# A change to a kernel

A Trainium2 kernel in raw Bass. Each change is traced through the code before it is run; then its result is given, and at the end why.

## The inputs

From the reference program:

~~~python
D_MODEL = 1024
BATCH = 1
SEQ = 512
DEPTH = 1
D_RNN = D_MODEL
N_LRU_BLOCKS = 16
LRU_BLOCK = D_RNN // N_LRU_BLOCKS
CONV_WIDTH = 4
LRU_C = 8.0
N_HEADS = 16
HEAD_DIM = 64
N_KV_GROUPS = 4
HEADS_PER_GROUP = N_HEADS // N_KV_GROUPS
D_ATTN = N_HEADS * HEAD_DIM
D_KV = N_KV_GROUPS * HEAD_DIM
CMP_LEN = 32
CMP_STRIDE = 16
CMP_HIDDEN = 256
SEL_LEN = 64
SEL_TOPK = 16
WINDOW = 512
Q_BLOCK = 64
FORCE_SCORE = 1e4
R_SEL = SEL_LEN // CMP_STRIDE
R_CMP = CMP_LEN // CMP_STRIDE
ALIBI_MAX_BIAS = 8.0
D_FF = 2816
D_PLE = 256
NORM_EPS = 1e-6
_IN_SIZES = (D_RNN, D_RNN, D_ATTN, D_KV, D_KV, D_KV, D_KV, D_KV, D_KV, 3 * N_HEADS, D_MODEL, D_MODEL)
D_IN = sum(_IN_SIZES)
IN_SPLITS = tuple(int(c) for c in np.cumsum(_IN_SIZES)[:-1])
DEPTH_2 = 2
CTX_LEN = 256
GRID_W = 64
N_HEADS_2 = 8
N_KV_HEADS = 2
GQA = N_HEADS_2 // N_KV_HEADS
ATTN_WIDTH = N_HEADS_2 * HEAD_DIM
KV_WIDTH = N_KV_HEADS * HEAD_DIM
WINDOW_2 = 128
ATTN_BLOCK = 128
ATTN_SCALE = HEAD_DIM ** -0.5
CHUNK = 128
def setup_inputs(seed=0):
    out = dict(first_inputs(seed))
    for name, value in second_inputs(seed + 1).items():
        if name != "x":
            out[name + "_2"] = value
    return out
def setup_inputs(seed=0):
    import zlib
    import numpy as np
    out = dict(_drawn_inputs(seed))
    spreads = {}
    factors = {'lru_ba': 7.438,
     'lru_bx': 5.674,
     'cmp_pos_k': 26.358,
     'cmp_pos_v': 3.229,
     'ple_b_gate': 23.205,
     'attn_sink_2': 46.497,
     'gm_bs_2': 23.555,
     'b_rg_2': 5.25,
     'b_re_2': 15.719,
     'ctx_2': 3.009}
    for name, (base, spread) in spreads.items():
        noise = np.random.default_rng([zlib.crc32(name.encode()), seed]).standard_normal(out[name].shape)
        drawn = base * np.exp(spread * noise) if base else spread * noise
        out[name] = jnp.asarray(drawn.astype(out[name].dtype))
    for name, factor in factors.items():
        out[name] = (out[name] * factor).astype(out[name].dtype)
    return out
~~~

## The kernel

This version passes the check below. Parts that the changes do not touch are left out, as marked.

~~~python
from contextlib import ExitStack, contextmanager
import itertools
import numpy as np
import concourse.bass as bass
from concourse import mybir
P = 128
F32 = mybir.dt.float32
U32 = mybir.dt.uint32
ALU = mybir.AluOpType
ACT = mybir.ActivationFunctionType
AX = mybir.AxisListType.X
D = 1024
KT = D // P
S = 512
ST = S // P
# ... lines 16 to 18 left out
FF = 2816
FT = FF // P
# ... lines 21 to 29 left out
C = 256
T = S + C
TT = T // P
NL = 2
H2, KV2 = 8, 2
NEXP, NEG, EPG = 32, 4, 8
# ... lines 36 to 41 left out
class Signal:
    def __init__(self, sem):
        self.sem, self.base = sem, 0
    def wait(self, eng, n):
        eng.wait_ge(self.sem, n + self.base)
    def passed(self, n):
        self.base += n
class Ring:
# ... lines 50 to 54 left out
        self.chunks, self.loads, self.uses = chunks, 0, 0
# ... lines 56 to 69 left out
    def take(self, eng, words=None, n=None):
        if n is None:
            n = self.uses
            self.uses += 1
        eng.wait_ge(self.landed[n % self.SLOTS], 16 * (n // self.SLOTS + 1))
        return self.view(n, words)
    def used(self, sem, value, n=None):
        self.last_use[self.uses - 1 if n is None else n] = (sem, value)
# ... lines 78 to 82 left out
        def _(sp):
            for s in signals:
                sp.sem_inc(s.sem, 1)
# ... lines 86 to 96 left out
            def _(dve):
                c.nc.vector.memset(c.mean_w[:, :], 1.0 / D)
                if c.stat_count == 1:
                    c.nc.vector.memset(c.ones[:, :], 1.0)
                    c.nc.vector.memset(c.eps[:, :], EPS)
        yield
def project(nc, out, weights, rhs, tiles=KT):
    for k in range(tiles):
        last = nc.tensor.matmul(out, weights[:, k * P:(k + 1) * P], rhs(k), start=(k == 0), stop=(k == tiles - 1))
    return last
NORM_WIDTH = 256
def norm_and_start(c, ios):
    nc, ps, X, H = c.nc, c.ps, c.X, c.H
    squared, rooted, var_ready = c.ph[0], c.ph[2], c.sig("ln_var_ready")
    npiece = S // NORM_WIDTH
    cols = lambda i: slice(i * NORM_WIDTH, (i + 1) * NORM_WIDTH)
# ... lines 113 to 116 left out
            def _(sp):
                for i, landed in enumerate(c.x_landed):
                    sp.dma_start(X[:, :, cols(i)], ios["xT"].rearrange("(k p) t -> p k t", p=P)[:, :, cols(i)])\
                        .then_inc(landed, 16)
                for dst, src in c.const_loads:
                    sp.dma_start(dst, src).then_inc(c.consts_landed, 16)
                for landed in c.x_landed:
                    sp.wait_ge(landed, 16)
                c.ring.feed(sp, Ring.SLOTS)
            @block.scalar
            def _(act):
                nc.scalar.activation(c.stat[:, 0:1], c.ones, ACT.Square)
                for i in range(npiece):
                    act.wait_ge(c.x_landed[i], 16)
                    nc.scalar.activation(SQ[:, :, cols(i)], X[:, :, cols(i)], ACT.Square).then_inc(squared.sem, 1)
                for i in range(npiece):
                    var_ready.wait(act, i + 1)
                    nc.scalar.activation(c.stat[:, cols(i)], ps[:, i, 0:NORM_WIDTH], ACT.Sqrt, bias=c.eps[:, 0:1])\
                        .then_inc(rooted.sem, 1)
            @block.tensor
            def _(pe):
                for i in range(npiece):
                    squared.wait(pe, i + 1)
                    for k in range(KT):
                        last = nc.tensor.matmul(ps[:, i, 0:NORM_WIDTH], c.mean_w[:, :], SQ[:, k, cols(i)],
                                                start=(k == 0), stop=(k == KT - 1))
                    last.then_inc(var_ready.sem, 1)
            @block.vector
            def _(dve):
                v = nc.vector
                dve.wait_ge(c.consts_landed, 16 * len(c.const_loads))
                for i in range(npiece):
                    rooted.wait(dve, i + 1)
                    v.reciprocal(c.rstd[:, cols(i)], c.stat[:, cols(i)])
                    dve.drain()
                    for k in range(KT):
                        v.scalar_tensor_tensor(out=H[:, k, cols(i)], in0=X[:, k, cols(i)], scalar=c.vec("g_mix_pre", k),
                                               in1=c.rstd[:, cols(i)], op0=ALU.mult, op1=ALU.mult)
        for x in (squared, rooted, var_ready):
            x.passed(npiece)
def recurrent_mixer(c):
    nc, H, Y, ps, ring = c.nc, c.H, c.Y, c.ps, c.ring
    with ExitStack() as ctx:
        def sb(name, shape):
            return ctx.enter_context(nc.sbuf_tensor(name, shape, F32))
        sem = c.sem
# ... lines 163 to 167 left out
        I = sb("lru_i", [P, S])
        A = sb("lru_a", [P, S])
# ... lines 170 to 179 left out
        z_ready = sem("rnn_z_ready")
        z_read = sem("rnn_z_read")
        xc_ready = sem("rnn_xc_ready")
        gates_ready = sem("rnn_gates_ready")
        gates_read = sem("rnn_gates_read")
        a_ready = sem("rnn_a_ready")
# ... lines 186 to 190 left out
            def _(pool):
                nc.gpsimd.memset(WG[:], 0.0).then_inc(zeroed, 1)
# ... lines 193 to 296 left out
            def _(sp):
                sp.wait_ge(zeroed, 1)
                for g, w in enumerate((c.ios["lru_wa"], c.ios["lru_wx"])):
                    for h in range(2):
                        sp.dma_start(WG[64 * h:64 * h + 64, g, :, 64 * h:64 * h + 64],
                                     w.rearrange("(t h) d e -> h d t e", h=2)[h]).then_inc(gates_w, 16)
                ring.feed(sp, ring.uses + Ring.SLOTS)
# ... lines 304 to 307 left out
def attention_inputs(c):
    nc, H, ps, ring, Q, KK = c.nc, c.H, c.ps, c.ring, c.Q, c.KK
    with ExitStack() as ctx:
        def sb(name, shape):
            return ctx.enter_context(nc.sbuf_tensor(name, shape, F32))
# ... lines 313 to 319 left out
        small = c.sem("cmp_small_landed")
        z_ready, z_read = c.att_z_ready, c.sem("att_z_read")
        swapped = c.sem("cmp_swapped")
        xb_ready, hid_ready = c.sem("cmp_blocks_ready"), c.sem("cmp_hidden_ready")
        hid_act, cc_ready = c.sem("cmp_hidden_gelu"), c.sem("cmp_ready")
        xb_zero = c.sem("cmp_blocks_zeroed")
        gates_ready = c.sem("att_gates_ready")
        with nc.Block(no_gpsimd_drain=True) as block:
            @block.gpsimd
            def _(pool):
                nc.gpsimd.memset(c.KCC[:], 0.0)
                nc.gpsimd.memset(XB[:], 0.0).then_inc(xb_zero, 1)
            @block.tensor
            def _(pe):
# ... lines 334 to 356 left out
                for chunk in range(2):
                    w = ring.take(pe).rearrange("p (s w) -> p s w", s=4)
                    for s in range(4):
                        pe.wait_ge(z_read, u - 5)
                        project(nc, ps[:, u % 6, :], w[:, s], lambda k: H[:, k, :]).then_inc(z_ready, 1)
# ... lines 362 to 365 left out
                    pe.wait_ge(xb_ready, b + 1)
# ... lines 367 to 371 left out
                    last.then_inc(hid_ready, 1)
                    ring.used(hid_ready, b + 1)
                pe.wait_ge(hid_act, 2)
# ... lines 375 to 384 left out
                last.then_inc(cc_ready, 1)
            @block.sync
            def _(sp):
                sp.dma_start(POS[:, :, :], c.ios["cmp_pos"]).then_inc(small, 16)
                sp.dma_start(WGT[:, :, :], c.ios["w_gates"].rearrange("(k p) n -> p k n", p=P)).then_inc(small, 16)
                for b, name in enumerate(("k", "v")):
                    sp.dma_start(W2[:, b, :, :], c.ios[f"cmp_{name}_w2"].rearrange("(k p) n -> p k n", p=P))\
                        .then_inc(c.w2_landed, 16)
                sp.wait_ge(z_read, 4)
                for h in range(2):
                    sp.dma_start(KCS[64 * h:64 * h + 64, :, :], KCV[64 - 64 * h:128 - 64 * h, :, :])\
                        .then_inc(swapped, 16)
                ring.feed(sp, ring.uses + 3)
            @block.scalar
            def _(act):
                for u in range(20):
# ... lines 401 to 411 left out
                    if u == 12:
                        act.wait_ge(gates_ready, 1)
                        nc.scalar.activation(c.G[:, :, :], ps[:, 6, 0:4 * 48].rearrange("p (i n) -> p i n", i=4),
                                             ACT.Sigmoid)
                for b in range(2):
                    act.wait_ge(hid_ready, b + 1)
                    nc.scalar.activation(HID[:, b, :, :],
                                         ps[:, 7 - b, 0:2 * P].rearrange("p (m n) -> p m n", m=2),
                                         ACT.Gelu_apprx_tanh).then_inc(hid_act, 1)
                act.wait_ge(cc_ready, 1)
# ... lines 422 to 427 left out
            def _(dve):
                dve.wait_ge(xb_zero, 1)
                dve.wait_ge(small, 32)
                dve.wait_ge(z_read, 4)
                dve.wait_ge(swapped, 32)
                for b in range(2):
                    if b:
                        dve.wait_ge(hid_ready, 1)
                    for h in range(2):
                        rows = slice(64 * h, 64 * h + 64)
                        for par in range(2):
                            src = (KCV if par == h else KCS)[rows, 2 * b:2 * b + 2, :]\
                                .rearrange("p a (n l e) -> p a n l e", l=8, e=2)[:, :, :, :, h]
                            dst = XB[rows, :, :].rearrange("p l (a b n) -> p b a n l", a=2, b=2)[:, par]
                            for q in range(2):
                                pos = POS[rows, b, 8 * q:8 * q + 8].unsqueeze(1).broadcast_to([64, NCMP, 8])
                                for a in range(2):
# ... lines 445 to 450 stand in the diff
        PC = ctx.enter_context(nc.sbuf_tensor("cmp_probs", [P, ST, 512], F32))
        ST_ = ctx.enter_context(nc.sbuf_tensor("cmp_stats", [P, 4, ST * NHEAD], F32))
        MASK = ctx.enter_context(nc.sbuf_tensor("cmp_mask", [P, ST, CPAD], F32))
        bias_in, mask_in = c.sem("cmp_bias_landed"), c.sem("cmp_mask_landed")
# ... lines 455 to 457 left out
        with nc.Block(no_gpsimd_drain=True) as block:
            @block.sync
            def _(sp):
                sp.dma_start(PC[:, :, :], c.ios["cmp_bias"]).then_inc(bias_in, 16)
                sp.dma_start(MASK[:, :, :], c.ios["cmp_mask"]).then_inc(mask_in, 16)
                for h in range(3):
                    sp.dma_start(c.bias[:, h, :], c.ios["causal_bias"][h]).then_inc(c.bias_in[h], 16)
            @block.tensor
            def _(pe):
# ... lines 467 to 477 left out
                for u in range(4):
                    project(nc, ps[:, 4 + u, :], gates_w[:, u], lambda k: H[:, k, :]).then_inc(c.gm_ready, 1)
# ... lines 480 to 521 left out
            def _(act):
                for i in range(ST):
                    act.wait_ge(to_exp, i + 1)
                    nc.scalar.activation(PC[:, i, :], PC[:, i, :], ACT.Exp).then_inc(exped, 1)
                act.wait_ge(c.gm_ready, 4)
                for u in range(4):
                    nc.scalar.activation(c.early_gates[:, u * S:(u + 1) * S], ps[:, 4 + u, :], ACT.Sigmoid)
TILES = 4
# ... lines 530 to 541 left out
def causal_attention(c):
    nc, ps, Q, KK = c.nc, c.ps, c.Q, c.KK
    with ExitStack() as ctx:
        def sb(name, shape):
            return ctx.enter_context(nc.sbuf_tensor(name, shape, F32))
        BIAS, bias_in, ring = c.bias, c.bias_in, c.ring
# ... lines 548 to 564 left out
        with nc.Block(no_gpsimd_drain=True) as block:
            @block.sync
            def _(sp):
                ring.feed(sp, c.early_chunk + Ring.SLOTS)
                for h in range(3, NHEAD):
                    m_ready.wait(sp, ((h - 3) // 2 * UNITS + UNITS - 1) * 4 + (2 if (h - 3) % 2 == 0 else 4))
                    sp.dma_start(BIAS[:, h % 3, :], c.ios["causal_bias"][h]).then_inc(bias_in[h % 3], 16)
            @block.tensor
            def _(pe):
                def step(r, k):
# ... lines 575 to 583 left out
                    if behind(r, k, 3, KT):
# ... lines 585 to 587 left out
                        half = own // TILES
# ... lines 589 to 597 left out
                        for m, (n, p, i, j) in enumerate(b for both in zip(*heads) for b in both):
                            g = 2 * half + p
                            last = nc.tensor.matmul(O[64 * p:64 * p + 64, i * P:(i + 1) * P],
                                                    c.Vt(br, j)[:, g * HD:(g + 1) * HD], PT[u % 2][:, n * P:(n + 1) * P],
                                                    start=False, stop=(u == UNITS - 1 and m >= 8),
                                                    skip_group_check=True)
# ... lines 604 to 693 left out
HALF = S // 2
def half(h):
    return slice(h * HALF, (h + 1) * HALF)
def half_mean(c, out, squares):
    for k in range(KT):
        last = c.nc.tensor.matmul(out, c.mean_w[:, :], squares[:, k], start=(k == 0), stop=(k == KT - 1))
# ... lines 700 to 705 left out
        last = v.scalar_tensor_tensor(out=out[:, k], in0=src[:, k, half(h)], scalar=c.vec(gain, k),
                                      in1=c.rstd[:, half(h)], op0=ALU.mult, op1=ALU.mult)
# ... lines 708 to 712 left out
def mixer_output(c):
    nc, ps, ring, H, X, Y, Q = c.nc, c.ps, c.ring, c.H, c.X, c.Y, c.Q
    with ExitStack() as ctx:
# ... lines 716 to 718 left out
        z_ready, z_read, y_ready = (c.sig(f"project_{n}").sem for n in ("z_ready", "z_read", "added"))
# ... lines 720 to 722 left out
        with nc.Block(no_gpsimd_drain=True) as block:
# ... lines 724 to 759 left out
            def _(act):
                a = nc.scalar
                for u in range(4, 12):
# ... lines 763 to 767 left out
                    else:
                        a.copy(H[:, u - KT, :], ps[:, u % 8, :]).then_inc(z_read, 1)
                def half_tile(u, h):
                    act.wait_ge(z_ready, u - 3 + 4 * h)
                    a.copy(H[:, u - KT, half(h)], ps[:, u - 12 if h else u % 8, 0:HALF]).then_inc(z_read, 1)
                def square(n):
# ... lines 774 to 778 left out
                    a.activation(SQ[:, h], (X if stage else H)[:, :, half(h)], ACT.Square).then_inc(squared.sem, 1)
# ... lines 780 to 798 left out
            def _(dve):
# ... lines 800 to 810 left out
                for n, (stage, h) in enumerate(order):
                    rooted.wait(dve, n + 1)
                    if stage:
                        last = half_scaled(c, dve, H[:, :, half(h)], X, "g_ffn_pre", h)
                    else:
                        half_scaled(c, dve, SQ[:, h], H, "g_mix_post", h)
                        dve.drain()
                        last = v.tensor_tensor(X[:, :, half(h)], X[:, :, half(h)], SQ[:, h], ALU.add)
                    last.then_inc(finished.sem, 1)
            @block.sync
            def _(sp):
                ring.feed(sp, ring.uses + Ring.SLOTS)
        c.sig("project_z_ready").passed(16)
        c.sig("project_z_read").passed(16)
# ... lines 825 to 836 stand in the diff
    with ExitStack() as ctx:
# ... lines 838 to 847 stand in the diff
        nada = NL * 12
# ... lines 849 to 875 stand in the diff
                for j, w in enumerate(ws):
                    project(nc, ps[:, 2 + j, 0:HALF], w, lambda k: A[:, k, half(0)], FT).then_inc(o_ready, 1)
                ple = ring.take(pe, n=ring.uses + len(order)).rearrange("p (s w) -> p s w", s=4)
                def second_half(j):
                    project(nc, ps[:, 4 + j, 0:HALF], ws[j], lambda k: A[:, k, half(1)], FT).then_inc(o_ready, 1)
                    ring.used(o_ready, KT + j + 1, n=at["down", KT - 2 + j])
                def mean(h):
                    pe.wait_ge(c.out_read, KT - 2)
                    pe.wait_ge(ada_used, nada + 1)
                    squared.wait(pe, h + 1)
                    half_mean(c, ps[:, 6 + h, 0:HALF], H[:, :, half(h)]).then_inc(var_ready.sem, 1)
                def early_gate(m):
                    finished.wait(pe, 1)
                    pe.wait_ge(ada_used, nada)
                    pe.wait_ge(c.out_read, KT)
                    project(nc, ps[:, m, 0:HALF], ple[:, m], lambda k: c.X[:, k, half(0)])
# ... lines 892 to 894 left out
                early_gate(0)
                mean(1)
                for m in range(1, 4):
                    early_gate(m)
            @block.scalar
# ... lines 900 to 908 stand in the diff
                def half_tile(j, h):
                    act.wait_ge(o_ready, KT - 1 + j + 2 * h)
                    nc.scalar.copy(out[:, KT - 2 + j, half(h)], ps[:, 2 + j + 2 * h, 0:HALF]).then_inc(c.out_read, 1)
                def square(h):
                    act.drain()
                    nc.scalar.activation(H[:, :, half(h)], out[:, :, half(h)], ACT.Square).then_inc(squared.sem, 1)
                def root(h):
                    var_ready.wait(act, h + 1)
                    nc.scalar.activation(c.stat[:, half(h)], ps[:, 6 + h, 0:HALF], ACT.Sqrt, bias=c.eps[:, 0:1])\
# ... lines 918 to 920 left out
                square(0)
                half_tile(0, 1)
                root(0)
                half_tile(1, 1)
                square(1)
# ... lines 926 to 952 stand in the diff
                    nc.vector.tensor_tensor(mod, mod, BA[:, l * 48:(l + 1) * 48].unsqueeze(2).broadcast_to([P, 48, 2]),
                                            ALU.add)
                    dve.drain()
                    for n in (1, 4):
                        scales = c.mod[:, l, 8 * n:8 * n + 8, :]
                        nc.vector.tensor_scalar(scales, scales, 1.0, None, ALU.add)
                product = CR[:, 1, 2 * P:2 * P + 2 * KT].rearrange("p (k v) -> p k v", v=2)
                for name, l, which in (("ln1_b0", 0, 3), ("ln1_b1", 1, 3), ("ln2_b0", 1, 0)):
                    bias = c.vecs[:, VECS.index(name), :]
                    shifts, scales = (c.mod[:, l, 8 * n:8 * n + 8, :] for n in (which, which + 1))
# ... lines 963 to 965 left out
                    nc.vector.tensor_tensor(shifts, shifts, product, ALU.add)
                    nc.vector.tensor_scalar(bias, bias, ALPHA, None, ALU.mult)
                nc.vector.memset(c.mean_w, 1.0 / D).then_inc(ada_used, 1)
                for h in range(2):
                    rooted.wait(dve, h + 1)
                    half_scaled(c, dve, H[:, :, half(h)], out, "g_ffn_post", h)
                    dve.drain()
                    nc.vector.tensor_tensor(c.X[:, :, half(h)], c.X[:, :, half(h)], H[:, :, half(h)], ALU.add)\
                        .then_inc(finished.sem, 1)
            @block.sync
            def _(sp):
# ... lines 977 to 991 stand in the diff
        PT_ = ctx.enter_context(nc.sbuf_tensor("ple_p", [P, 2, S], F32))
        SG = ctx.enter_context(nc.sbuf_tensor("ple_gate", [P, KT, S], F32))
        p_in, z_ready, s_ready, t_ready = (c.sem("ple_p_landed"), c.sem("ple_z_ready"), c.sem("ple_gate_ready"),
                                           c.sem("ple_proj_ready"))
        added = c.sem("ple_scaled")
        with nc.Block(no_gpsimd_drain=True) as block:
            @block.tensor
            def _(pe):
                for j in range(KT):
# ... lines 1001 to 1005 left out
                    project(nc, ps[:, j % 4, cols], w[:, j % 4], lambda k: X[:, k, cols]).then_inc(z_ready, 1)
# ... lines 1007 to 1010 left out
                for j in range(KT):
                    if j >= 4:
                        pe.wait_ge(added, j - 3)
                    project(nc, ps[:, 4 + j % 4, :], w[:, j], lambda k: PT_[:, k, :], 2).then_inc(t_ready, 1)
                ring.used(t_ready, KT)
            @block.scalar
            def _(act):
                for j in range(KT):
                    act.wait_ge(z_ready, j + 1)
                    nc.scalar.activation(SG[:, j, :], ps[:, j % 4, :], ACT.Sigmoid, bias=c.vec("ple_b", j))\
                        .then_inc(s_ready, 1)
            @block.vector
            def _(dve):
                dve.wait_ge(s_ready, KT)
                for j in range(KT):
                    dve.wait_ge(t_ready, j + 1)
                    nc.vector.tensor_tensor(SG[:, j, :], SG[:, j, :], ps[:, 4 + j % 4, :], ALU.mult)\
                        .then_inc(added, 1)
                    dve.drain()
                    nc.vector.tensor_tensor(X[:, j, 0:S], X[:, j, 0:S], SG[:, j, :], ALU.add)
# ... lines 1031 to 1037 stand in the diff
UW = T + 3
RW = NEG + NEXP
FIXED = (0, NEXP - 1)
NSTREAM = 3
class Units:
    def __init__(self, cap, tokens, rising):
        self.cap, self.tokens, self.rising = cap, tokens, rising
        self.groups, self.cols = P // cap, D * cap // P
# ... lines 1046 to 1055 left out
NKEY = 2 * NEXP
# ... lines 1057 to 1068 left out
    for a, b, i, at, mask in ((0, 1, 1, 128, 0), (1, 0, 1, 128, 0), (0, 1, 2, 256, 384), (1, 0, 2, 256, 384)))
# ... lines 1070 to 1074 left out
        a, at = segs[0][0], 768 if k < 2 else 0
# ... lines 1076 to 1090 left out
    at = slice(l * NEXP + e, l * NEXP + e + 1) if isinstance(e, int) else bass.ds(e + l * NEXP, 1)
    up = [ios[n][at].rearrange("e (h p c) n -> p (e h) (c n)", h=2, c=4) for n in ("w1", "w3")]
    return up + [ios["w2"][at].rearrange("e (g p c) n -> p (e g) (c n)", g=2, c=2)]
def second_setup(c):
    c.signals = {}
    c.spare = []
    def sig(name):
        if name not in c.signals:
            c.signals[name] = Signal(c.sem(name))
# ... lines 1100 to 1108 left out
        def _(dve):
            for k in range(KT):
                for v, (at, width) in enumerate(parts):
                    nc.vector.tensor_scalar(HX[:, k, at:at + width], c.X[:, k, at:at + width],
                                            c.mod[:, l, 8 * (n + 1) + k, v:v + 1], c.mod[:, l, 8 * n + k, v:v + 1],
                                            ALU.mult, ALU.add)
def mixer_inputs(c, l, HX, MIX, K, VG, parts):
    nc, ps, ring = c.nc, c.ps, c.ring
# ... lines 1117 to 1119 left out
    with ExitStack() as ctx:
        def sb(name, shape):
            return ctx.enter_context(nc.sbuf_tensor(f"{name}_{l}", shape, F32))
        UP, CX = sb("conv_in", [P, 2, UW]), sb("conv_cx", [P, 2, T])
# ... lines 1124 to 1126 left out
        consts, z_ready, z_read = c.sig("stage_transfers_landed"), c.sig("mix2_z_ready"), c.sig("mix2_z_read")
# ... lines 1128 to 1149 left out
        with nc.Block(no_gpsimd_drain=True) as block:
            @block.tensor
            def _(pe):
# ... lines 1153 to 1170 left out
                for u, (tile, at, n) in enumerate(pieces):
# ... lines 1172 to 1178 left out
                    if tile == 8 and at == 0:
# ... lines 1180 to 1182 left out
                        for h in range(2):
                            for i in range(ntok):
                                for g in (2 * h, 2 * h + 1):
                                    bank, to = (4 + h, i * P) if i < ST else (3, h * C + (i - ST) * P)
# ... lines 1187 to 1198 left out
            def _(sp):
                for dst, src in ((COS[:, :], "rope_cos"), (SIN[:, :], "rope_sin"), (ROT[:, :], "rope_rot")):
                    sp.dma_start(dst, c.ios[src]).then_inc(consts.sem, 16)
                sp.dma_start(WS[:, :, :], c.ios["gm_w"][l]).then_inc(consts.sem, 16)
                sp.dma_start(BS[:, :, :], c.ios["gm_b"][l]).then_inc(consts.sem, 16)
                sp.dma_start(CW[:, :, :], c.ios["conv2"][l]).then_inc(consts.sem, 16)
                ring.feed(sp, ring.uses + Ring.SLOTS)
# ... lines 1206 to 1228 left out
            def _(dve):
# ... lines 1230 to 1267 left out
                for h in range(2):
                    for n, (start, width) in enumerate(parts):
                        if start < ntok * P:
                            chunks = width // P
# ... lines 1272 to 1298 left out
def window_attention(c, l, MIX, K, VG):
    nc, ps = c.nc, c.ps
    plan = window_steps(l < NL - 1)
    width = T if l < NL - 1 else S
    with ExitStack() as ctx:
        def sb(name, shape):
            return ctx.enter_context(nc.sbuf_tensor(f"{name}_{l}", shape, F32))
# ... lines 1306 to 1332 left out
            def _(sp):
                sp.dma_start(MASK[:, :], c.ios["win_mask"]).then_inc(consts.sem, 16)
                sp.dma_start(SINK[:, :], c.ios["sink"][l]).then_inc(consts.sem, 16)
# ... lines 1336 to 1449 left out
    nc, ps, ring = c.nc, c.ps, c.ring
    with ExitStack() as ctx:
        Z = ctx.enter_context(nc.sbuf_tensor(f"mix2_out_{l}", [P, 4, S], F32))
        z_ready, z_read, added = c.sig("project_z_ready"), c.sig("project_z_read"), c.sig("project_added")
# ... lines 1454 to 1480 left out
            def _(dve):
                for u, (tile, v, at, n) in enumerate(pieces):
                    z_read.wait(dve, u + 1)
                    x = c.X[:, tile, at:at + n]
                    nc.vector.scalar_tensor_tensor(out=x, in0=x, scalar=ALPHA, in1=Z[:, u % 4, 0:n],
                                                   op0=ALU.mult, op1=ALU.add).then_inc(added.sem, 1)
            @block.sync
            def _(sp):
                ring.feed(sp, ring.uses + Ring.SLOTS)
        for s in (z_ready, z_read, added):
            s.passed(len(pieces))
def layer_norm(c, n, gain, modulated, router):
    nc, ps, X = c.nc, c.ps, c.X
# ... lines 1494 to 1506 left out
    with ExitStack() as ctx:
        def sb(name, shape):
            c.stat_count = c.stat_count + 1
            return ctx.enter_context(nc.sbuf_tensor(f"{name}{c.stat_count}", shape, F32))
        VAR = sb("ln_var", [P, 2, T])
        HX, l, which = modulated
        SQ = HX
        cols = lambda i: slice(i * WIDTH, (i + 1) * WIDTH)
# ... lines 1515 to 1556 left out
            def _(sp):
                router.load(sp)
                for t in range(per * npiece):
                    row_act.wait(sp, t + 1)
                    row_dve.wait(sp, t + 1)
                    sp.dma_start(c.tokens[t * P:(t + 1) * P, :], router.ROW[:, t % 3, :])\
                        .then_inc(router.stored[t % 3].sem, 16)
# ... lines 1564 to 1622 left out
class Router:
    def __init__(self, c, ctx, l):
        def sb(name, shape):
            return ctx.enter_context(c.nc.sbuf_tensor(f"{name}_{l}", shape, F32))
# ... lines 1627 to 1634 left out
        ios = self.c.ios
# ... lines 1636 to 1639 left out
def route(c, l, router, R, nt):
    nc, ps, units_of = c.nc, c.ps, UNITS[l]
    cap, nblk, steps = units_of.cap, units_of.most, units_of.steps
    with ExitStack() as ctx:
        def sb(name, shape, dt=F32):
            return ctx.enter_context(nc.sbuf_tensor(f"{name}_{l}", shape, dt))
# ... lines 1646 to 1653 left out
        TC, TS = sb("table_columns", [P, 24]), sb("table_scratch", [P, 5, NKEY])
# ... lines 1655 to 1667 left out
            def _(sp):
                for b in range(3):
                    router.stored[b].wait(sp, 16 * len(range(b, nt, 3)))
# ... lines 1671 to 1705 left out
            def _(act):
                to_exp.wait(act, 1)
                nc.scalar.activation(GE[:, 0:nt, :], GE[:, 0:nt, :], ACT.Exp)
                nc.scalar.activation(V1[:, 3, 0, 0:nt], V1[:, 2, 0, 0:nt], ACT.Exp).then_inc(exped.sem, 1)
# ... lines 1710 to 1903 left out
                v.tensor_scalar(R.index[:, 0:nblk], ps[:, 5, 0:nblk], const("half"), None, ALU.add).then_inc(placed.sem, 1)
# ... lines 1905 to 1926 left out
class Routing:
    def __init__(self, c, ctx, gathers, l):
        def sb(name, shape, dt, ctx=ctx):
            return ctx.enter_context(c.nc.sbuf_tensor(f"{name}_{l}", shape, dt))
        self.slot, self.gate = sb("slots", [P, 2, TT], U32), sb("expert_gates", [P, 2, TT], F32)
# ... lines 1932 to 1936 left out
def experts(c, l, R, nt):
    nc, ps, ring = c.nc, c.ps, c.ring
    units = UNITS[l]
    cap, groups, cols, tiles = units.cap, units.groups, units.cols, units.tiles
    quarters, hidden_rows = groups == 4, slice(0, 2 * units.cap)
    with ExitStack() as ctx:
        def sb(name, shape, dt=F32):
            return ctx.enter_context(nc.sbuf_tensor(f"{name}_{l}", shape, dt))
# ... lines 1945 to 1972 left out
        with nc.Block() as block:
# ... lines 1974 to 1994 left out
                def weights(loads, it, b, m):
                    if b == 2:
                        if quarters and m == 0:
                            third_copied.wait(pe, it)
                        else:
                            third_landed[m].wait(pe, it * 16 + 16)
                        return THIRD[:, m, :]
                    pe.wait_ge(landed[m].sem, loads)
                    return ring.buf[:, (slot0[m] + 3 * b) % Ring.SLOTS, :]
# ... lines 2004 to 2077 left out
            def _(act):
# ... lines 2079 to 2081 left out
                def load(m, src, slot=None):
                    to = m if slot is None else slot
# ... lines 2084 to 2183 left out
            def _(sp):
# ... lines 2185 to 2190 left out
                with sp.Fori(0, loads) as it:
# ... lines 2192 to 2194 left out
                    for m, src in enumerate(expert_chunks(c.ios, l, expert)):
                        landed[m].wait(sp, it * 16)
                        sp.wait_ge(done[m].sem, freed)
                        slot = stream * 3 + slot0[m] if slot0[m] < 3 else stream * -3 + slot0[m]
# ... lines 2199 to 2207 left out
def combine_and_norm(c, l, R, nt, rows, gain, bias, modulated=None, store=None):
    nc, ps, X = c.nc, c.ps, c.X
# ... lines 2210 to 2219 left out
    with ExitStack() as ctx:
        def sb(name, shape):
            c.stat_count = c.stat_count + 1
            return ctx.enter_context(nc.sbuf_tensor(f"{name}{c.stat_count}", shape, F32))
        VAR = sb("ln_var", [P, 2, nt * P])
        if modulated:
            HX, to, which = modulated
# ... lines 2227 to 2229 left out
        cols = lambda i: slice(i * WIDTH, (i + 1) * WIDTH)
# ... lines 2231 to 2236 left out
            def _(pool):
                for i in range(nt):
                    if i >= NBUF:
                        turned.wait(pool, i - NBUF + 1)
                    for k, y in enumerate((Y1[i % NBUF], Y2[i % NBUF])):
                        pool.indirect_dma_start(y, None, c.expert_out,
                                                bass.IndirectOffsetOnAxis(R.slot[:, k, i:i + 1], 0))\
                            .then_inc(rows_in[i % NBUF].sem, 16)
# ... lines 2245 to 2347 left out
            def _(sp):
                combined.wait(sp, nt)
                c.ring.feed(sp, c.ring.uses + Ring.SLOTS)
                if store:
                    for i in range(npiece):
                        shifted.wait(sp, i + 1)
                        sp.dma_start(c.ios["outT"].rearrange("(k p) t -> p k t", p=P)[:, :, cols(i)],
                                     X[:, :, cols(i)]).then_inc(store.sem, 16)
                    store.wait(sp, 16 * npiece)
# ... lines 2357 to 2363 left out
def second_block(c):
# ... lines 2365 to 2368 left out
        def _(dve):
            nc.vector.memset(c.mean_w[:, :], 1.0 / D)
    def sb(name, shape, l, stack):
        return stack.enter_context(nc.sbuf_tensor(f"{name}_{l}", shape, F32))
# ... lines 2373 to 2377 left out
    both, seq = [(0, S), (S, C)], [(0, S)]
    for l in range(NL):
# ... lines 2380 to 2394 left out
        with ExitStack() as moe:
            HX = sb("moe_in", [P, KT, T], l, moe)
# ... lines 2397 to 2406 left out
        else:
            Y = sb("choice_rows", [P, 2 * nt, D], l, routing)
# ... lines 2409 to 2485 left out
def build_program(nc, ios):
    with ExitStack() as ctx:
        c = Core()
        c.nc, c.ios = nc, ios
        def sb(name, shape, dt=F32):
            return ctx.enter_context(nc.sbuf_tensor(name, shape, dt))
        def sem(name):
            return ctx.enter_context(nc.semaphore(name))
        c.sem = sem
        c.sb = sb
        c.ring = Ring(nc, ctx, chunk_list(ios))
        c.ps = ctx.enter_context(nc.psum_tensor("psum", [P, 8, 512], F32))
        c.X = sb("residual", [P, KT, T])
        ones_eps, c.ident = sb("ones_and_eps", [P, 2]), sb("identity", [P, P])
        c.ones, c.eps = ones_eps[:, 0:1], ones_eps[:, 1:2]
        c.vecs = sb("vectors", [P, len(VECS), KT])
# ... lines 2502 to 2508 stand in the diff
        c.mod = sb("modulations", [P, NL, 48, 2])
        second_setup(c)
        with ExitStack() as first:
            def fsb(name, shape, stack=first):
                return stack.enter_context(nc.sbuf_tensor(name, shape, F32))
            c.H = fsb("normed", [P, KT, S])
# ... lines 2515 to 2536 left out
def kernel(**inputs):
# ... lines 2538 to 2558 left out
    ffn = _np.stack([tiles(gu[:, :FF]), tiles(gu[:, FF:])], 1).reshape(2 * FT, P, D)
# ... lines 2560 to 2600 left out
    maps, ios = {}, {}
# ... lines 2602 to 2604 left out
        ios[name] = nc.dram_tensor(f"in_{name}_dram", v.shape, _mybir.dt.from_np(v.dtype), kind="ExternalInput").ap()
# ... lines 2606 to 2609 left out
~~~

## The check

Each version is built for the chip and then run in the instruction-level simulator with its race detector on. The run must end, and the outputs must be finite and agree with the reference within bounds. A version can fail by a data race, a semaphore race, a deadlock, NaN or inf, wrong values, a read of memory that it has not written, or a refusal by the build. The simulator fills memory that was never written with NaN and refuses most reads of bytes that still belong to an earlier tile.

## Change 1, to the kernel above

~~~diff
--- before.py
+++ after.py
@@ -445,6 +445,10 @@
                                     last = nc.vector.tensor_tensor(dst[:, a, 0:NCMP, 8 * q:8 * q + 8],
                                                                    src[:, a, q:q + NCMP, :], pos, ALU.add)
                     last.then_inc(xb_ready, 1)
+    for s, n in ((small, 32), (swapped, 32), (xb_ready, 2), (hid_ready, 2), (hid_act, 2), (cc_ready, 1), (xb_zero, 1),
+                 (gates_ready, 1)):
+        c.spare.append(Signal(s))
+        c.spare[-1].passed(n)
 def compressed_probs(c):
     nc, ps, Q, H, ring = c.nc, c.ps, c.Q, c.H, c.ring
     with ExitStack() as ctx:
@@ -825,12 +829,13 @@
         c.sig("project_added").passed(KT)
         for x in (squared, rooted, finished, var_ready):
             x.passed(len(order))
+FFN_ADA = 12
 def ffn_chunk_order(ffn, down, ada):
     out, ada = [], list(ada)
-    for chunk in ffn:
-        out += [chunk, ada.pop(0), ada.pop(0)]
-    for chunk in down:
-        out += [chunk] + ([ada.pop(0)] if ada else [])
+    for i, chunk in enumerate(ffn):
+        out += [chunk] + [ada.pop(0) for _ in range(0 if i == 0 else 2 if i in (4, 8) else 1)]
+    for i, chunk in enumerate(down):
+        out += [chunk] + [ada.pop(0) for _ in range(2 if i < 4 else 1)]
     return out
 def feed_forward(c, out):
     nc, ps, ring, H = c.nc, c.ps, c.ring, c.H
@@ -838,10 +843,12 @@
         A = ctx.enter_context(nc.sbuf_tensor("ffn_hidden", [P, FT, S], F32))
         CR = ctx.enter_context(nc.sbuf_tensor("condition_rows", [P, 2, D], F32))
         BA = ctx.enter_context(nc.sbuf_tensor("ada_bias", [P, NL * 48], F32))
+        U3 = ctx.enter_context(nc.sbuf_tensor("ffn_sum3", [P, HALF], F32))
         z_ready, silu_ready, a_ready = c.sem("ffn_z_ready"), c.sem("ffn_silu_ready"), c.sem("ffn_hidden_ready")
         o_ready = c.sem("ffn_out_ready")
         cond_in, cond_silu, ada_used = c.sem("conditions_landed"), c.sem("conditions_silu"), c.sem("ada_chunks_used")
-        x_in = c.sem("context_landed")
+        token_sums, weight_sums, first_copied, diagonal, crossed = (c.spare.pop() for _ in range(5))
+        zeros_in = c.x_in
         squared, rooted, finished, var_ready = c.ph[0], c.ph[2], c.ph[3], c.sig("ln_var_ready")
         c.stat = c.rstd = CR[:, 0, 0:S]
         c.mean_w = CR[:, 1, 0:P]
@@ -849,27 +856,89 @@
         order = ffn_chunk_order([("ffn", i) for i in range(FT // 2)], [("down", i) for i in range(KT)],
                                 [("ada", i) for i in range(nada)])
         at = {which: ring.uses + n for n, which in enumerate(order)}
+        KH = KT // 2
+        PLAIN = 2
+        B11, B12, B21, B22 = H[:, 0:KH, half(0)], H[:, 0:KH, half(1)], H[:, KH:KT, half(0)], H[:, KH:KT, half(1)]
+        scratch = out.rearrange("p k t -> p (k t)")
+        T1, T2, T4 = (scratch[:, n * KH * HALF:(n + 1) * KH * HALF].rearrange("p (k t) -> p k t", k=KH) for n in range(3))
+        T3 = B12
+        tail = scratch[:, 3 * KH * HALF:]
+        U2 = lambda p: tail[:, (p % 2) * HALF:(p % 2 + 1) * HALF]
+        UP = tail[:, 2 * HALF:4 * HALF]
+        slot = lambda n: c.X[:, 2 * n:2 * n + 2, S:T]
+        S1, S2, S4 = (lambda p: slot(2 * p % 3)), (lambda p: slot(3)), (lambda p: slot((2 * p + 1) % 3))
+        in_slot = lambda s: lambda k: s[:, k // 2, (k % 2) * P:(k % 2 + 1) * P]
+        in_chunk = lambda w: lambda k: w[:, k * P:(k + 1) * P]
+        COPIED, SIXTH, FIRST, SEVENTH, FIFTH, FOURTH, LAST = range(1, 8)
+        zs = lambda p, which: 2 * PLAIN + 7 * p + which
+        bank = lambda j: (0, 1, 4) if j % 2 == 0 else (2, 3, 5)
         with nc.Block(no_gpsimd_drain=True) as block:
+            @block.gpsimd
+            def _(pool):
+                g = nc.gpsimd
+                for p, j in enumerate(range(PLAIN, FT)):
+                    w = ring.take(pool, n=at["ffn", j // 2]).rearrange("p (s w) -> p s w", s=4)
+                    quarter = lambda tile, h: w[:, 2 * (j % 2) + tile, h * KH * P:(h + 1) * KH * P]\
+                        .rearrange("p (a b) -> p a b", a=2)
+                    A11, A12, A21, A22 = quarter(0, 0), quarter(0, 1), quarter(1, 0), quarter(1, 1)
+                    if p >= 2:
+                        pool.wait_ge(z_ready, zs(p - 2, LAST))
+                    g.tensor_tensor(S1(p), A21, A22, ALU.add).then_inc(weight_sums.sem, 1)
+                    pool.drain()
+                    if p >= 1:
+                        pool.wait_ge(z_ready, zs(p - 1, SIXTH))
+                    g.tensor_tensor(S2(p), S1(p), A11, ALU.subtract).then_inc(weight_sums.sem, 1)
+                    g.tensor_tensor(A21, A11, A21, ALU.subtract).then_inc(weight_sums.sem, 1)
+                    pool.drain()
+                    if p >= 1:
+                        pool.wait_ge(z_ready, zs(p - 1, FIFTH))
+                    g.tensor_tensor(S4(p), A12, S2(p), ALU.subtract).then_inc(weight_sums.sem, 1)
             @block.tensor
             def _(pe):
-                for j in range(FT):
+                def product(to, weights, rhs, starts=True, stops=True):
+                    for k in range(KH):
+                        last = nc.tensor.matmul(to, weights(k), rhs[:, k], start=(starts and k == 0),
+                                                stop=(stops and k == KH - 1), skip_group_check=not (starts and stops))
+                    last.then_inc(z_ready, 1)
+                for j in range(PLAIN):
                     if j % 2 == 0:
                         w = ring.take(pe, n=at["ffn", j // 2]).rearrange("p (s w) -> p s w", s=4)
                     for s in range(2):
-                        if j >= 3:
-                            pe.wait_ge(a_ready, j - 2)
-                        cols = slice(HALF if j < 2 else 0, S)
-                        project(nc, ps[:, 2 * (j % 3) + s, cols], w[:, 2 * (j % 2) + s], lambda k: H[:, k, cols])\
+                        project(nc, ps[:, 2 * j + s, half(1)], w[:, 2 * (j % 2) + s], lambda k: H[:, k, half(1)])\
                             .then_inc(z_ready, 1)
                     if j % 2:
                         ring.used(z_ready, 2 * j + 2, n=at["ffn", j // 2])
+                for p, j in enumerate(range(PLAIN, FT)):
+                    if j % 2 == 0:
+                        w = ring.take(pe, n=at["ffn", j // 2]).rearrange("p (s w) -> p s w", s=4)
+                    quarter = lambda tile, h: in_chunk(w[:, 2 * (j % 2) + tile, h * KH * P:(h + 1) * KH * P])
+                    a, d, b = bank(j)
+                    pe.wait_ge(a_ready, j - 1)
+                    product(ps[:, a, 0:HALF], quarter(0, 0), B11, stops=False)
+                    if p == 0:
+                        token_sums.wait(pe, 3)
+                    weight_sums.wait(pe, 4 * p + 2)
+                    product(ps[:, b, 0:HALF], in_slot(S2(p)), T2)
+                    first_copied.wait(pe, p + 1)
+                    product(ps[:, a, 0:HALF], quarter(0, 1), B21, starts=False)
+                    if p == 0:
+                        token_sums.wait(pe, 4)
+                    weight_sums.wait(pe, 4 * p + 3)
+                    product(ps[:, b, HALF:S], quarter(1, 0), T3)
+                    product(ps[:, d, 0:HALF], in_slot(S1(p)), T1, stops=False)
+                    product(ps[:, a, HALF:S], quarter(1, 1), T4)
+                    diagonal.wait(pe, p + 1)
+                    weight_sums.wait(pe, 4 * p + 4)
+                    product(ps[:, d, 0:HALF], in_slot(S4(p)), B22, starts=False)
+                    if j % 2:
+                        ring.used(z_ready, zs(p, LAST), n=at["ffn", j // 2])
                 for j in range(KT - 2):
                     w = ring.take(pe, FT * P, n=at["down", j])
                     pe.wait_ge(a_ready, FT)
                     if j >= 2:
                         pe.wait_ge(c.out_read, j - 1)
                     elif j == 0:
-                        pe.wait_ge(ada_used, FT - 1)
+                        pe.wait_ge(ada_used, FFN_ADA)
                     project(nc, ps[:, 6 + j % 2, :], w, lambda k: A[:, k, :], FT).then_inc(o_ready, 1)
                     ring.used(o_ready, j + 1, n=at["down", j])
                 ws = [ring.take(pe, FT * P, n=at["down", j]) for j in (KT - 2, KT - 1)]
@@ -900,9 +969,19 @@
             def _(act):
                 act.wait_ge(cond_in, 48)
                 nc.scalar.activation(CR[:, :, :], CR[:, :, :], ACT.Silu).then_inc(cond_silu, 1)
-                for j in range(FT):
+                for j in range(PLAIN):
                     act.wait_ge(z_ready, 2 * j + 1)
-                    nc.scalar.activation(A[:, j, :], ps[:, 2 * (j % 3), :], ACT.Silu).then_inc(silu_ready, 1)
+                    nc.scalar.activation(A[:, j, :], ps[:, 2 * j, :], ACT.Silu).then_inc(silu_ready, 1)
+                for p, j in enumerate(range(PLAIN, FT)):
+                    a, d, b = bank(j)
+                    act.wait_ge(z_ready, zs(p, COPIED))
+                    if p >= 2:
+                        crossed.wait(act, p - 1)
+                    nc.scalar.copy(U2(p), ps[:, a, 0:HALF]).then_inc(first_copied.sem, 1)
+                    act.wait_ge(z_ready, zs(p, FIRST))
+                    nc.scalar.activation(A[:, j, half(0)], ps[:, a, 0:HALF], ACT.Silu)
+                    crossed.wait(act, p + 1)
+                    nc.scalar.activation(A[:, j, half(1)], A[:, j, half(1)], ACT.Silu).then_inc(silu_ready, 1)
                 for j in range(KT - 2):
                     act.wait_ge(o_ready, j + 1)
                     nc.scalar.copy(out[:, j, :], ps[:, 6 + j % 2, :]).then_inc(c.out_read, 1)
@@ -926,27 +1005,60 @@
                 root(1)
             @block.vector
             def _(dve):
-                def modulation(i, product):
-                    w = ring.take(dve, n=at["ada", i]).rearrange("p (t w) -> p t w", t=4)
-                    for t in range(4):
-                        for v in range(2):
-                            dve.drain()
-                            last = nc.vector.scalar_tensor_tensor(
-                                out=product, in0=w[:, t], scalar=1.0, in1=CR[:, v, :], op0=ALU.mult, op1=ALU.mult,
-                                accum_out=c.mod[:, i // 12, 4 * (i % 12) + t, v:v + 1])
-                    last.then_inc(ada_used, 1)
-                    ring.used(ada_used, i + 1, n=at["ada", i])
-                for j in range(FT):
+                v = nc.vector
+                def modulation_steps(chunks, product):
+                    for i in chunks:
+                        w = ring.take(dve, n=at["ada", i]).rearrange("p (t w) -> p t w", t=4)
+                        for t in range(4):
+                            for n in range(2):
+                                dve.drain()
+                                last = v.scalar_tensor_tensor(
+                                    out=product, in0=w[:, t], scalar=1.0, in1=CR[:, n, :], op0=ALU.mult, op1=ALU.mult,
+                                    accum_out=c.mod[:, i // 12, 4 * (i % 12) + t, n:n + 1])
+                                if t == 3 and n == 1:
+                                    last.then_inc(ada_used, 1)
+                                    ring.used(ada_used, i + 1, n=at["ada", i])
+                                yield
+                early = modulation_steps(range(FFN_ADA), ps[:, 6:8, :].rearrange("p a b -> p (a b)"))
+                def modulate_some(n):
+                    for _ in range(n):
+                        next(early, None)
+                v.tensor_tensor(T1, B12, B11, ALU.subtract).then_inc(token_sums.sem, 1)
+                dve.drain()
+                v.tensor_tensor(T2, B22, T1, ALU.subtract).then_inc(token_sums.sem, 1)
+                dve.drain()
+                v.tensor_tensor(T4, T2, B21, ALU.subtract).then_inc(token_sums.sem, 1)
+                for j in range(PLAIN):
                     dve.wait_ge(silu_ready, j + 1)
                     dve.wait_ge(z_ready, 2 * j + 2)
-                    nc.vector.tensor_tensor(A[:, j, :], A[:, j, :], ps[:, 2 * (j % 3) + 1, :], ALU.mult)\
-                        .then_inc(a_ready, 1)
-                    if j == 0:
-                        dve.wait_ge(cond_silu, 1)
-                    if j < FT - 1:
-                        modulation(j, ps[:, 6:8, :].rearrange("p a b -> p (a b)"))
-                for i in range(FT - 1, nada):
-                    modulation(i, ps[:, 0:2, :].rearrange("p a b -> p (a b)"))
+                    v.tensor_tensor(A[:, j, :], A[:, j, :], ps[:, 2 * j + 1, :], ALU.mult).then_inc(a_ready, 1)
+                dve.drain()
+                v.tensor_tensor(T3, B22, B12, ALU.subtract).then_inc(token_sums.sem, 1)
+                dve.wait_ge(cond_silu, 1)
+                for p, j in enumerate(range(PLAIN, FT)):
+                    a, d, b = bank(j)
+                    first_copied.wait(dve, p + 1)
+                    dve.wait_ge(z_ready, zs(p, SIXTH))
+                    v.tensor_tensor(U2(p), U2(p), ps[:, b, 0:HALF], ALU.add)
+                    modulate_some(2)
+                    dve.drain()
+                    dve.wait_ge(z_ready, zs(p, SEVENTH))
+                    v.tensor_tensor(U3[:, :], U2(p), ps[:, b, HALF:S], ALU.add)
+                    dve.drain()
+                    dve.wait_ge(z_ready, zs(p, FIFTH))
+                    v.tensor_tensor(UP[:, half(1)], U3[:, :], ps[:, d, 0:HALF], ALU.add).then_inc(diagonal.sem, 1)
+                    modulate_some(1)
+                    dve.wait_ge(z_ready, zs(p, FOURTH))
+                    v.tensor_tensor(UP[:, half(0)], U3[:, :], ps[:, a, HALF:S], ALU.subtract)
+                    dve.wait_ge(z_ready, zs(p, LAST))
+                    v.tensor_tensor(A[:, j, half(1)], U2(p), ps[:, d, 0:HALF], ALU.add).then_inc(crossed.sem, 1)
+                    modulate_some(2 if p % 5 else 1)
+                    dve.drain()
+                    dve.wait_ge(silu_ready, j + 1)
+                    v.tensor_tensor(A[:, j, :], A[:, j, :], UP, ALU.mult).then_inc(a_ready, 1)
+                modulate_some(8 * FFN_ADA)
+                for _ in modulation_steps(range(FFN_ADA, nada), ps[:, 0:2, :].rearrange("p a b -> p (a b)")):
+                    pass
                 dve.drain()
                 for l in range(NL):
                     mod = c.mod[:, l, :, :]
@@ -977,15 +1089,17 @@
                 for v, name in enumerate(("cond", "cond_ctx")):
                     sp.dma_start(CR[:, v, :], c.ios[name].partition_broadcast(P)).then_inc(cond_in, 16)
                 sp.dma_start(BA[:, :], c.ios["b_ada"]).then_inc(cond_in, 16)
-                sp.dma_start(c.X[:, :, S:T], c.ios["ctxT"].rearrange("(k p) t -> p k t", p=P)).then_inc(x_in, 16)
                 written = UNITS[0].least * UNITS[0].cap
                 sp.dma_start(c.expert_out[written:, :], c.ios["zeros"].partition_broadcast(SLOTS - written))\
-                    .then_inc(x_in, 16)
+                    .then_inc(zeros_in, 16)
                 ring.uses += len(order)
                 ring.feed(sp, ring.uses + Ring.SLOTS)
-                sp.wait_ge(x_in, 32)
+                sp.wait_ge(zeros_in, 16)
         for x in (squared, rooted, finished, var_ready):
             x.passed(2)
+        for x, n in ((token_sums, 4), (weight_sums, 4 * (FT - PLAIN)), (first_copied, FT - PLAIN),
+                     (diagonal, FT - PLAIN), (crossed, FT - PLAIN)):
+            x.passed(n)
 def per_layer_embedding(c):
     nc, ps, ring, X = c.nc, c.ps, c.ring, c.X
     with ExitStack() as ctx:
@@ -1031,7 +1145,9 @@
             @block.sync
             def _(sp):
                 sp.dma_start(PT_[:, :, :], c.ios["pT"].rearrange("(k p) t -> p k t", p=P)).then_inc(p_in, 16)
+                sp.dma_start(X[:, :, S:T], c.ios["ctxT"].rearrange("(k p) t -> p k t", p=P)).then_inc(c.x_in, 16)
                 ring.feed(sp, ring.uses + Ring.SLOTS)
+                sp.wait_ge(c.x_in, 32)
 NPIECE = 384
 H2_ORDER = [h for t in range(4) for h in (t, 4 + t)]
 U_AT = {0: 1, S: S + 2}
@@ -2502,7 +2618,7 @@
         c.vec = lambda name, k: c.vecs[:, VECS.index(name), k:k + 1]
         c.x_landed, c.consts_landed = [sem("x_landed0"), sem("x_landed1")], sem("consts_landed")
         c.att_z_ready, c.gm_ready = sem("att_z_ready"), sem("attn_gates_projected")
-        c.w2_landed, c.out_read = sem("cmp_w2_landed"), sem("ffn_out_read")
+        c.w2_landed, c.out_read, c.x_in = sem("cmp_w2_landed"), sem("ffn_out_read"), sem("context_landed")
         c.ph = [Signal(sem(f"{name}")) for name in
                 ("stage_squares_or_tiles", "stage_partial_sums", "stage_means", "stage_inverse")]
         c.const_loads = [(c.ident[:, :], ios["ident"]), (c.vecs[:, :, :], ios["vecs"])]
~~~

### Trace

1. Hunks in order.
- 445: eight spent semaphores go into `c.spare` with bases 32, 32, 2, 2, 2, 1, 1, 1.
- 825: `FFN_ADA = 12` and a new chunk order.
- 838: `U3` [128, 256]; five signals popped from `c.spare`; `zeros_in = c.x_in`.
- 849: seven products per tile j = 2..21. `T1`, `T2`, `T4`, `U2`, `UP` live in `out`, `T3` over `H[:, 0:4, half(1)]`, `S1/S2/S4` in `c.X[:, :, S:T]`. New GpSimd block; banks (a, d, b) = (0, 1, 4) or (2, 3, 5).
- 900: ScalarE copies `U2` and applies Silu by halves.
- 926: VectorE forms the sums; modulation becomes a generator on banks 6:8, later 0:2.
- 977, 1031, 2502: the context load moves to `per_layer_embedding`; `c.x_in` becomes global.

2. Do the bases match? Pops give `token_sums` = `gates_ready` (1), `weight_sums` = `xb_zero` (1), `first_copied` = `cc_ready` (1), `diagonal` = `hid_act` (2), `crossed` = `hid_ready` (2). Printed increments: `xb_zero` once, `cc_ready` once, `hid_act` and `hid_ready` once per b in two trips. The increment of `gates_ready` and the rest of `sig` are left out.

3. Chunk order: 11 ffn chunks pop 0+1+1+1+2+1+1+1+2+1+1 = 12; 8 down chunks pop 4·2+4·1 = 12; total 24 = `nada`. Early steps needed: 12·8 = 96; supplied: 20·5 − 4 (p = 0, 5, 10, 15) = 96. Cumulative steps by p are 4, 9, 14, 19, 24, 28, 33, so ada4 (step 32, position 9) is taken at p = 6, when ffn4 (position 8) is in use. ada11 directly follows ffn10 and is needed around p = 18. Consumption follows ring order; `Ring.SLOTS` is left out.

4. Algebra. S1 = A21+A22, S2 = S1−A11, `A21` := A11−A21, S4 = A12−S2; T1 = B12−B11, T2 = B22−T1, T4 = T2−B21, T3 = B22−B12. Products in issue order: P1 = A11·B11, P6 = S2·T2, P2 = A12·B21, P7 = `A21`·T3, P5 = S1·T1, P4 = A22·T4, P3 = S4·B22, matching COPIED..LAST = 1..7 after 4 plain increments. Gate half 0 = P1+P2; `U2` = P1+P6; `U3` = U2+P7; up half 1 = U3+P5; up half 0 = U3−P4; gate half 1 = U2+P5+P3. These are the Winograd identities.

5. Shapes. With `out` at 8·512 = 4096 words, three T of 1024 leave a tail of 1024: `U2` 2×256, `UP` 512. A weight quarter is 512 words viewed [2, 256], equal to `slot(n)`; `in_slot` maps k = 0..3 to (0,0), (0,128), (1,0), (1,128). GpSimd operands are all SBUF. Each VectorE sum has one PSUM input, which is legal.

6. GpSimd slots. S1 uses 0, 2, 1, 0; S4 uses 1, 0, 2, 1. S1(2) = slot 1 = S4(0), read by P3(0): closed by `zs(p - 2, LAST)` = 11. S4(1) = slot 0 = S1(0), read by P5(0): `zs(p - 1, FIFTH)` = 9. S2 waits `zs(p - 1, SIXTH)`. At p = 19, S1 = 38 % 3 = 2 = S4(17) = 35 % 3, the same wait. `pool.drain()` stands between S1 and the overwrite of `A21`, and between S2 and S4. The slot is released on `zs(p, LAST)`, behind `weight_sums` 4p+4, so the reload follows GpSimd.

7. `T3` overwrites B12, read by plain matmuls: `dve.wait_ge(z_ready, 2 * j + 2)` = 4 precedes it, and `T1`'s read is drained. `token_sums` 3 covers T1, T2, T4; 4 covers T3.

8. Written-bits. P1 starts bank a, P6 goes to b, P2 adds to a with no start between. P5 starts d, P4 starts a after P2, P3 adds to d. The Trainium skill, "PSUM — Partial Sum Buffer", states that a first matmul clears bits over the bank, not data, so P1+P2 and P6 remain readable. Accumulation is right.

9. Bank reuse across tiles: j = 2 waits `a_ready` 1 (banks 0, 1 consumed), j = 3 waits 2, j = 21 waits 20 (tile 19 finished, including both Silus through `silu_ready`). The mid-group reads are guarded: P2 by `first_copied`, P3 by `diagonal`. `U2(p)` waits `crossed` p−1.

10. Bank b inside one tile, p = 0. VectorE runs `v.tensor_tensor(U2(p), U2(p), ps[:, b, 0:HALF], ALU.add)` after `first_copied` 1 and `z_ready` 6: bank 4, columns 0:256, 128 partitions. TensorE issues `product(ps[:, b, HALF:S], quarter(1, 0), T3)`: bank 4, columns 256:512. Is either ordered behind the other? P7 waits on `first_copied` 1, `token_sums` 4 and `weight_sums` 3. `token_sums` 4 comes from T3, earlier than the read; the GpSimd increments depend on the landing of the weight chunk and on `z_ready` of earlier tiles; the read carries no increment. VectorE does not wait for SEVENTH (8) until after the read. The first VectorE signal TensorE awaits later is `diagonal`, three products on. The same PSUM page states that two engines on one bank and quadrant collide even at disjoint columns. Both sides are released by the same `first_copied` increment, with only P2's four matmuls between. The pair is unordered, on every p.

11. Bank a, p = 0. `nc.scalar.activation(A[:, j, half(0)], ps[:, a, 0:HALF], ACT.Silu)` follows `z_ready` 7 and has no increment. P4, `product(ps[:, a, HALF:S], quarter(1, 1), T4)`, has no wait on ScalarE after `first_copied`. VectorE's read of `ps[:, a, HALF:S]` waits only `z_ready` 10, so it is unordered with that Silu as well, and the page counts read against read. Two more conflicts, on bank 0.

12. Same-engine neighbours on VectorE: drains separate `U2` from `U3`, `U3` from its readers, and the `UP` writes from the final multiply. The Silu on half 1 waits `crossed` p+1.

13. Down phase: `pe.wait_ge(ada_used, FFN_ADA)` frees banks 6 and 7; copies into `out` follow `o_ready`, behind `a_ready` 22, when the scratch is dead. Late modulation on banks 0:2 follows tile 20's multiply.

14. `c.x_in` reaches 16 with the zeros and 32 with the context; each wait has one transfer in flight. The context overwrites the S slots one block later, after P3(19), and is awaited before the second block reads it. `U3` adds 1 KiB; the total cannot be formed.

15. Weighing. Values, counts and SBUF hazards close. The unordered same-bank pairs of steps 10 and 11 lack an ordering edge on every schedule. The first met is bank 4 at j = 2, VectorE reading columns 0:256 against P7 writing 256:512. Since the bytes are disjoint, a detector that compared addresses only would let the version through. The forecast is a data race by PSUM bank conflict.

Verdict before the run: it fails with a data race (chance of passing: 22 in 100).

### Result

The version failed with a data race.

~~~text
PsumBankConflict: PSUM bank conflict (core 0): DVE READ(psum) and the earlier PE WRITE(psum) both use PSUM bank 4, partitions 0-31, and nothing orders them: the earlier instruction is PE instruction #1590 and engine DVE is only synchronized with PE instructions through #1582.
Prior Instruction I-4247 :  PE Matmult out=[dt.float32@psum_set+2304:[[4096, 128], [1, 256]]] in=[dt.float32@normed_set+1792:[[4096, 128], [1, 256]], dt.float32@weight_ring_set+9600:[[24576, 128], [1, 128]]] start_tensor_calc=False stop_tensor_calc=True tile_size=(128, 128) tile_position=(0, 0)  update:S[ffn_z_ready]++1
Current Instruction I-5415 : DVE TensorTensor wait:S[ffn_z_ready]>=6 out=[dt.float32@ffn_out_set+3072:[[4096, 128], [1, 256]]] in=[dt.float32@ffn_out_set+3072:[[4096, 128], [1, 256]], dt.float32@psum_set+2048:[[4096, 128], [1, 256]]] op=AluOpType.add 
~~~

## Trying a fix

Step 10 found this: at p = 0 the DVE read I-5415 takes bank 4, columns 0:256, while P7's matmul, PE #1590, writes columns 256:512; DVE is synchronized only through #1582. Step 11's pairs on bank 0 are mended too, by counting `U2` reads and half-0 Silus.

~~~diff
--- before.py
+++ after.py
@@ -920,11 +920,11 @@
                     weight_sums.wait(pe, 4 * p + 2)
                     product(ps[:, b, 0:HALF], in_slot(S2(p)), T2)
-                    first_copied.wait(pe, p + 1)
+                    first_copied.wait(pe, 2 * p + 1)
                     product(ps[:, a, 0:HALF], quarter(0, 1), B21, starts=False)
-                    if p == 0:
-                        token_sums.wait(pe, 4)
+                    token_sums.wait(pe, 5 + p)
                     weight_sums.wait(pe, 4 * p + 3)
                     product(ps[:, b, HALF:S], quarter(1, 0), T3)
                     product(ps[:, d, 0:HALF], in_slot(S1(p)), T1, stops=False)
+                    first_copied.wait(pe, 2 * p + 2)
                     product(ps[:, a, HALF:S], quarter(1, 1), T4)
                     diagonal.wait(pe, p + 1)
@@ -980,5 +980,5 @@
                     nc.scalar.copy(U2(p), ps[:, a, 0:HALF]).then_inc(first_copied.sem, 1)
                     act.wait_ge(z_ready, zs(p, FIRST))
-                    nc.scalar.activation(A[:, j, half(0)], ps[:, a, 0:HALF], ACT.Silu)
+                    nc.scalar.activation(A[:, j, half(0)], ps[:, a, 0:HALF], ACT.Silu).then_inc(first_copied.sem, 1)
                     crossed.wait(act, p + 1)
                     nc.scalar.activation(A[:, j, half(1)], A[:, j, half(1)], ACT.Silu).then_inc(silu_ready, 1)
@@ -1038,7 +1038,7 @@
                 for p, j in enumerate(range(PLAIN, FT)):
                     a, d, b = bank(j)
-                    first_copied.wait(dve, p + 1)
+                    first_copied.wait(dve, 2 * p + 1)
                     dve.wait_ge(z_ready, zs(p, SIXTH))
-                    v.tensor_tensor(U2(p), U2(p), ps[:, b, 0:HALF], ALU.add)
+                    v.tensor_tensor(U2(p), U2(p), ps[:, b, 0:HALF], ALU.add).then_inc(token_sums.sem, 1)
                     modulate_some(2)
                     dve.drain()
@@ -1098,5 +1098,5 @@
         for x in (squared, rooted, finished, var_ready):
             x.passed(2)
-        for x, n in ((token_sums, 4), (weight_sums, 4 * (FT - PLAIN)), (first_copied, FT - PLAIN),
+        for x, n in ((token_sums, 4 + FT - PLAIN), (weight_sums, 4 * (FT - PLAIN)), (first_copied, 2 * (FT - PLAIN)),
                      (diagonal, FT - PLAIN), (crossed, FT - PLAIN)):
             x.passed(n)
~~~

P7 now follows the `U2` read, and P4 follows the half-0 Silu, which also puts VectorE's later bank-a read behind that Silu. Each counter has one incrementing engine, so its increments stay ordered; totals become 24 and 40. The new waits need only products issued earlier, so no cycle appears. No memory or semaphore is added. The remaining risk is a fault this one hid, in left-out lines or in the moved context load. Chance of passing: 80 in 100.

The patched version passed the check.

The run confirms that the new waits, with the two totals raised to match, satisfy the check; the patched version was not run on a chip. The patch cures the fault. It gives up overlap inside a tile: P7 waits for the `U2` read, and P4 for the half-0 Silu. The Silu hunk, added for step 11's pairs, was not tested alone. Issuing P5 before P7 would place the first wait later, but needs the `z_ready` numbers reordered.

## Why change 1 failed

The rule that decides the case comes from the Trainium skill, "PSUM — Partial Sum Buffer": two engines must be ordered per bank and quadrant, even at disjoint columns. By that page an overlap on a chip raises a collision error and readers mostly get wrong data (not run).

Before the change each product of a tile had a bank of its own, `2 * (j % 3)` or the next one, and `pe.wait_ge(a_ready, j - 2)` guarded its reuse.

The trace in hindsight. Step 10 decided it, naming the pair, the bank and both column ranges as the message reports them. Step 5 says "Each VectorE sum has one PSUM input"; that holds for the five sums of a tile, not for `T1` to `T4`, whose inputs are all in SBUF. Step 3 is false in one place, "ffn4 (position 8)": the order ffn0, ffn1, ada0, ffn2, ada1, ffn3, ada2, ffn4 puts it at position 7, with ada3 at 8. The verdict did not rest on either. The result settles the doubt in step 15: the detector compares banks, not only addresses. The message's offset 3072 in `ffn_out` confirms where step 5 puts the tail. Steps 2, 3 and 14 rested on left-out lines (`gates_ready`, `Ring.SLOTS`, the space total); the patched version passed with them unchanged. Step 11's conflicts were never reported: the first run stopped earlier, and the patch ordered them before the second.

To carry over. When a change packs two matmul results into the column halves of one PSUM bank, list every TensorE write and every ScalarE or VectorE access per bank and quadrant, and find an order by semaphores, direct or through other engines, for each cross-engine pair. Disjoint columns do not order anything.
